# A change to a kernel

A Trainium2 kernel in Tile. Each change is traced through the code before it is run; then its result is given, and at the end why.

## The inputs

From the reference program:

~~~python
D_MODEL = 1024
BATCH = 1
SEQ = 1024
DEPTH = 1
CONV_DIM = D_MODEL
CONV_KERNEL = 31
SSM_EXPAND = 2
SSM_DIM = SSM_EXPAND * D_MODEL
SSM_HEAD_DIM = 64
SSM_HEADS = SSM_DIM // SSM_HEAD_DIM
SSM_GROUPS = 4
SSM_STATE = 128
SSM_CONV = 4
SSM_CHUNK = 128
SSM_BC = 2 * SSM_GROUPS * SSM_STATE
FFN_DIM = 2816
FFN_CONV = 3
DN_ALPHA = (2 * DEPTH) ** 0.25
DN_BETA = (8 * DEPTH) ** -0.25
LN_EPS = 1e-5
RMS_EPS = 1e-5
IN_SIZES = (2 * CONV_DIM, SSM_DIM, SSM_DIM + SSM_BC, SSM_HEADS, D_MODEL, D_MODEL)
IN_DIM = sum(IN_SIZES)
kernel_name = "hybrid_conformer_ssd_deepnorm"
_drawn_inputs = setup_inputs
def setup_inputs(seed: int = 0) -> dict:
    key = jax.random.key(seed)
    ks = jax.random.split(key, 32)
    f32 = jnp.float32
    nrm = lambda k, shape, s: (jax.random.normal(k, shape, f32) * s).astype(f32)
    gain = lambda k, shape: 1.0 + 0.05 * jax.random.normal(k, shape, f32)
    small = lambda k, shape: 0.02 * jax.random.normal(k, shape, f32)
    dt0 = jnp.exp(jax.random.uniform(ks[12], (DEPTH, SSM_HEADS), f32)
                  * (math.log(0.1) - math.log(0.001)) + math.log(0.001))
    return {
        "x": jax.random.normal(ks[0], (BATCH, SEQ, D_MODEL), f32),
        "ln_in_g": gain(ks[1], (D_MODEL,)),
        "ln_in_b": small(ks[2], (D_MODEL,)),
        "w_in": nrm(ks[3], (DEPTH, D_MODEL, IN_DIM), D_MODEL ** -0.5),
        "conv_dw_w": nrm(ks[4], (DEPTH, CONV_KERNEL, CONV_DIM), CONV_KERNEL ** -0.5),
        "conv_dw_b": small(ks[5], (DEPTH, CONV_DIM)),
        "conv_ln_g": gain(ks[6], (DEPTH, CONV_DIM)),
        "conv_ln_b": small(ks[7], (DEPTH, CONV_DIM)),
        "w_conv_out": nrm(ks[8], (DEPTH, CONV_DIM, D_MODEL), DN_BETA * CONV_DIM ** -0.5),
        "ssm_conv_w": nrm(ks[9], (DEPTH, SSM_CONV, SSM_DIM + SSM_BC), SSM_CONV ** -0.5),
        "ssm_conv_b": small(ks[10], (DEPTH, SSM_DIM + SSM_BC)),
        "ssm_dt_bias": dt0 + jnp.log(-jnp.expm1(-dt0)),
        "ssm_a_log": jnp.log(jax.random.uniform(ks[13], (DEPTH, SSM_HEADS), f32, 1.0, 16.0)),
        "ssm_d": gain(ks[14], (DEPTH, SSM_HEADS)),
        "ssm_norm_w": gain(ks[15], (DEPTH, SSM_DIM)),
        "w_ssm_out": nrm(ks[16], (DEPTH, SSM_DIM, D_MODEL), DN_BETA * SSM_DIM ** -0.5),
        "w_o": nrm(ks[17], (DEPTH, D_MODEL, D_MODEL), DN_BETA * D_MODEL ** -0.5),
        "ln1_g": gain(ks[18], (DEPTH, D_MODEL)),
        "ln1_b": small(ks[19], (DEPTH, D_MODEL)),
        "w_ffn_up": nrm(ks[20], (DEPTH, D_MODEL, 2 * FFN_DIM), DN_BETA * D_MODEL ** -0.5),
        "ffn_dw_w": nrm(ks[21], (DEPTH, FFN_CONV, 2 * FFN_DIM), FFN_CONV ** -0.5),
        "ffn_dw_b": small(ks[22], (DEPTH, 2 * FFN_DIM)),
        "w_ffn_down": nrm(ks[23], (DEPTH, FFN_DIM, D_MODEL), DN_BETA * FFN_DIM ** -0.5),
        "ln2_g": gain(ks[24], (DEPTH, D_MODEL)),
        "ln2_b": small(ks[25], (DEPTH, D_MODEL)),
    }
def setup_inputs(seed=0):
    import zlib
    import numpy as np
    out = dict(_drawn_inputs(seed))
    spreads = {}
    factors = {'ln_in_b': 2.68,
     'conv_dw_b': 8.0,
     'conv_ln_g': 8.0,
     'conv_ln_b': 43.425,
     'ssm_conv_b': 8.0,
     'ssm_d': 8.0,
     'ssm_norm_w': 6.706,
     'ln1_b': 2.833,
     'ffn_dw_b': 8.0,
     'ln2_b': 2.812}
    for name, (base, spread) in spreads.items():
        noise = np.random.default_rng([zlib.crc32(name.encode()), seed]).standard_normal(out[name].shape)
        drawn = base * np.exp(spread * noise) if base else spread * noise
        out[name] = __import__('jax').numpy.asarray(drawn.astype(out[name].dtype))
    for name, factor in factors.items():
        out[name] = (out[name] * factor).astype(out[name].dtype)
    return out
~~~

## The kernel

This version passes the check below. Parts that the changes do not touch are left out, as marked.

~~~python
from contextlib import ExitStack
import concourse.bass as bass
import concourse.tile as tile
from concourse import mybir
from concourse.masks import make_identity, make_lower_triangular, make_upper_triangular
from concourse._compat import with_exitstack
F32 = mybir.dt.float32
F32R = mybir.dt.float32r
AF = mybir.ActivationFunctionType
ALU = mybir.AluOpType
AX = mybir.AxisListType
PSUM = bass.MemoryType.PSUM
DRAM = bass.MemoryType.DRAM
P = 128
D = 1024
T = 1024
HALF = 512
KD = D // P
FF = 2816
NF = FF // P
KC = 31
HEADS = 32
GROUPS = 4
HP = 64
ALPHA = 2.0 ** 0.25
EPS = 1e-5
PC_DTB = 0
PC_CW = 1
PC_CB = PC_CW + 8 * KC
PC_LG = PC_CB + 8
PC_LB = PC_LG + 8
PC_SW = PC_LB + 8
PC_SB = PC_SW + 24 * 4
PC_FW = PC_SB + 24
PC_FB = PC_FW + 44 * 3
PC_SD = PC_FB + 44
PC_NW = PC_SD + 16
PC_N = PC_NW + 16
RW_ING, RW_INB, RW_1G, RW_1B, RW_2G, RW_2B = (i * D for i in range(6))
RW_AL = 6 * D
RW_N = RW_AL + HEADS
CT_A, CT_G, CT_X, CT_B, CT_C, CT_GA, CT_GB, CT_Z = 0, 8, 16, 32, 36, 40, 48, 56
CT_N = 72
# ... lines 44 to 59 left out
):
    nc = tc.nc
    V, A, G, TE, SY = nc.vector, nc.scalar, nc.gpsimd, nc.tensor, nc.sync
    def pool(name, bufs=1, **kw):
        return tc.tile_pool(name=name, bufs=bufs, reuse_waits="tile", **kw)
    const = ctx.enter_context(tc.tile_pool(name="const", bufs=1))
    big = ctx.enter_context(tc.tile_pool(name="big", bufs=2))
    wst = ctx.enter_context(tc.tile_pool(name="wst", bufs=3))
    wsp = ctx.enter_context(tc.tile_pool(name="wsp", bufs=3))
    dram = ctx.enter_context(tc.tile_pool(name="scr", bufs=1, space=DRAM))
    pacc = ctx.enter_context(tc.tile_pool(name="pacc", bufs=4, space=PSUM))
    psm = ctx.enter_context(tc.tile_pool(name="psm", bufs=4, space=PSUM))
    n_ps = [0]
    def bank(which):
        n_ps[0] += 1
        pl, tag = (pacc, "acc") if which else (psm, "sm")
        return pl.tile([P, 512], F32, tag=tag, name=f"{tag}{n_ps[0]}")
    ident = const.tile([P, P], F32, name="ident")
# ... lines 78 to 80 left out
    upper = statep.tile([P, P], F32, name="upper")
    make_upper_triangular(nc, upper, 1.0, diag=True)
    later = statep.tile([P, P], F32, name="later")
    make_lower_triangular(nc, later, 1.0, diag=False)
    ones = statep.tile([P, P], F32, name="ones")
    V.memset(ones, 1.0)
    mean_w = const.tile([P, P], F32, name="mean_w")
    V.memset(mean_w, 1.0 / D)
    eps = const.tile([P, 1], F32, name="eps")
    V.memset(eps, EPS)
    quads = const.tile([P, HEADS], F32, name="quads")
# ... lines 92 to 94 left out
    pc = const.tile([P, PC_N + 80], F32, name="pc")
    a_log = statep.tile([P, HEADS], F32, name="a_log")
    u_halo = statep.tile([P, 24, 3], F32, name="u_halo")
    G.memset(u_halo, 0.0)
    v_halo = statep.tile([P, 8, KC - 1], F32, name="v_halo")
    G.memset(v_halo, 0.0)
    states = [statep.tile([P, HALF], F32, name=f"state{g}") for g in range(GROUPS)]
    dts = [statep.tile([P, 4, HEADS], F32, name=n) for n in ("dtv", "wds")]
    edc = statep.tile([P, 2, 4, HEADS], F32, name="edc")
    acs = statep.tile([P, 4, HEADS], F32, name="acs")
    h_scr = [dram.tile([HALF, D], F32, name=f"h_scr{i}") for i in range(2)]
    h1_scr = dram.tile([T, D], F32, name="h1_scr")
    first_scr = [dram.tile([2, P, HALF], F32, name=f"first_scr{j}") for j in range(NF)]
    NK = NF // 2
    b11_scr = [dram.tile([P, HALF], F32, name=f"b11_scr{k}") for k in range(NK)]
    t1_scr = [dram.tile([P, HALF], F32, name=f"t1_scr{k}") for k in range(NK)]
    b2_scr, t32_scr = (
        [dram.tile([P, T], F32, name=f"{n}_scr{k}") for k in range(NK)] for n in ("b2", "t32")
    )
    acs_scr = [dram.tile([P, P], F32, name=f"acs_scr{i}") for i in range(2)]
    nrm_scr = [dram.tile([4, P], F32, name=f"nrm_scr{i}") for i in range(2 * GROUPS)]
    c_scr = [dram.tile([8, P, HALF], F32, name=f"c_scr{i}") for i in range(2)]
    g_scr = [dram.tile([8, P, HALF], F32, name=f"g_scr{i}") for i in range(2)]
    low_scr = {
        ct: dram.tile([P, D], F32, name=f"low_scr{ct}")
# ... lines 120 to 122 left out
    y_scr = [dram.tile([8, P, HALF], F32, name=f"y_scr{i}") for i in range(2)]
    def weights(src, name, keep=None, kept=None):
        with tc.high_priority(offset=4000):
            st = wst.tile([P, D], F32, tag="st", name=f"st_{name}")
            SY.dma_start(st, src)
            w = wsp.tile([P, 2, D], F32R, tag="w", name=f"w_{name}")
# ... lines 129 to 138 left out
    def col_weights(hh, ct):
        scr = low_scr.get(ct)
        return weights(
            wcol[ct], f"c{hh}_{ct}", None if hh else scr, scr if hh else None
        )
    def big_tile(name):
        return big.tile([P, 2, KD, HALF], F32R, tag="big", name=name)
    def mm3(ps, wa, xa, start, stop, more=False):
        TE.matmul(ps, wa(0), xa(0), start=start, stop=False, skip_group_check=more)
        TE.matmul(ps, wa(0), xa(1), start=False, stop=False, skip_group_check=more)
        TE.matmul(ps, wa(1), xa(0), start=False, stop=stop, skip_group_check=more)
    def project(ps, w, xs):
        for k in range(KD):
            mm3(
                ps,
                lambda i: w[:, i, k * P : (k + 1) * P],
                lambda i: xs[:, i, k, :],
                k == 0,
                k == KD - 1,
            )
    def split_to(dst, j, src):
        A.copy(dst[:, 0, j, :], src)
        V.tensor_tensor(
            out=dst[:, 1, j, :], in0=src, in1=dst[:, 0, j, :].bitcast(F32), op=ALU.subtract
        )
    def transpose_to(dst, src, t, k0, n):
        for q in range(0, n, 4):
            pt = bank(0)
            for i in range(4):
                TE.transpose(
                    pt[:, i * P : (i + 1) * P], src[:, (q + i) * P : (q + i + 1) * P], ident
                )
            pv = pt.rearrange("p (k t) -> p k t", k=4)
            hi = dst[:, 0, k0 + q : k0 + q + 4, t * P : (t + 1) * P]
            lo = dst[:, 1, k0 + q : k0 + q + 4, t * P : (t + 1) * P]
            A.copy(hi, pv)
            V.tensor_tensor(out=lo, in0=pv, in1=hi.bitcast(F32), op=ALU.subtract)
    def row(pl, start, n, name, tag=None, eng=SY):
        r = pl.tile([P, n], F32, tag=tag or name, name=name)
        eng.dma_start(r, prow[start : start + n].partition_broadcast(P))
        return r
    def ln_part(pl, t, st, q):
        V.bn_stats(out=st[:, q, :], in_=t[:, q * 512 : (q + 1) * 512])
    def ln_stats(pl, tiles, name, sts=None):
        n = len(tiles)
        mv = pl.tile([P, n, 2], F32, tag="ln_mv", bufs=2, name=f"mv_{name}")
        rs = pl.tile([P, n], F32, tag="ln_rs", bufs=2, name=f"rs_{name}")
        for i, t in enumerate(tiles):
            if sts:
                st = sts[i]
            else:
                st = pl.tile([P, 2, 6], F32, tag="ln_st", bufs=2, name=f"st_{name}{i}")
                for q in range(2):
                    ln_part(pl, t, st, q)
            V.bn_aggr(out=mv[:, i, :], in_=st)
        A.activation(out=rs, in_=mv[:, :, 1], func=AF.Sqrt, bias=eps)
        V.reciprocal(out=rs, in_=rs)
        return mv, rs
    def ln_apply(t, mv, rs, i, g, b):
        V.scalar_tensor_tensor(
            out=t, in0=t, scalar=mv[:, i, 0:1], in1=g, op0=ALU.subtract, op1=ALU.mult
        )
        V.scalar_tensor_tensor(
            out=t, in0=t, scalar=rs[:, i : i + 1], in1=b, op0=ALU.mult, op1=ALU.add
        )
    def warm(n):
        with tc.high_priority(offset=6000):
            pt = bank(0)
            for i in range(n):
                q = i % 4 * P
                TE.transpose(pt[:, q : q + P], ident, ident)
    def ln_in_first():
        hT = big_tile("hT0")
        with pool("lnin0", side="right") as pl:
            xts, gb = [], []
            for t in range(4):
                with tc.high_priority(offset=6000 if t < 2 else 3500):
                    xt = pl.tile([P, D], F32, tag="x", bufs=4, name=f"x0_{t}")
                    SY.dma_start(xt, x[t * P : (t + 1) * P, :])
                    xts.append(xt)
                    if t == 0:
                        for i, n in enumerate(("in_g", "in_b")):
                            gb.append(pl.tile([P, D], F32, name=n))
# ... lines 222 to 231 left out
    def ln_in_second(pl):
        hT = big_tile("hT1")
        gb = [pl.tile([P, D], F32, tag=tag, name=f"in1_{tag}") for tag in ("stats", "sq")]
        for i in range(2):
            G.dma_start(gb[i], gin[i])
        for t in range(4):
            xt = pl.tile([P, D], F32, tag=f"c{t}", name=f"x1_{t}")
# ... lines 239 to 244 left out
    def time_steps(pl, hh, ps):
        dtc = pl.tile([P, HALF], F32, tag="rstd", name=f"dtc{hh}")
# ... lines 247 to 258 left out
        work = pl.tile([P, 8 * P], F32, tag="m", name=f"sp{hh}")
# ... lines 260 to 297 left out
        by_head = pl.tile([P, P], F32, tag="cbm", name=f"sp_rows{hh}")
# ... lines 299 to 308 left out
    def column(hh, hT, ct):
        ps = bank(1)
        project(ps, col_weights(hh, ct), hT)
        return ps
    def dt_columns(hh, hT):
        with tc.high_priority(offset=4000):
            st = wst.tile([P, D], F32, tag="st", name=f"st_dt{hh}")
# ... lines 316 to 331 left out
    def first_columns(hh, hT, cts):
# ... lines 333 to 336 left out
        for q in range(2):
            ts = slice(q * 256, (q + 1) * 256)
            for n, (i, j) in enumerate(((0, 0), (1, 0), (0, 1))):
                for w, ps in zip(ws, pss):
                    for k in range(KD):
                        TE.matmul(
                            ps[:, ts],
                            w[:, i, k * P : (k + 1) * P],
                            hT[:, j, k, ts],
                            start=n == 0 and k == 0,
                            stop=n == 2 and k == KD - 1,
                        )
        return [dt_columns(hh, hT)] + pss
    def conv4(pl, hh, ps, j, o=None):
        u = pl.tile([P, HALF + 3], F32, tag="u", bufs=3, name=f"u{hh}_{j}")
        if o is None:
            o = pl.tile([P, HALF], F32, tag="xbc", bufs=4, name=f"xbc{hh}_{j}")
# ... lines 354 to 370 left out
    def glu(pl, hh, hT, i):
# ... lines 372 to 376 left out
        v = pl.tile([P, HALF + KC - 1], F32, tag="v", bufs=4, name=f"v{hh}_{i}")
        s = pl.tile([P, HALF], F32, tag="sig", name=f"sig{hh}_{i}")
# ... lines 379 to 384 left out
    def conv31(pl, hh, vs):
        accs = {}
        for i, v in vs:
            wc = PC_CW + i * KC
            c = statep.tile([P, HALF], F32, tag="c", bufs=2, name=f"c{hh}_{i}")
# ... lines 390 to 412 left out
    def z_gate(pl, hh, hT, g):
        zs = pl.tile([P, 4, HALF], F32, tag="zs", bufs=2, name=f"zs{hh}_{g}")
        for i in range(4):
            A.activation(out=zs[:, i, :], in_=column(hh, hT, CT_Z + 4 * g + i), func=AF.Silu)
        return zs
    def ssd_group(pl, hh, g, xT, BT, CT, zs):
        S = states[g]
        h8 = slice(8 * g, 8 * g + 8)
        def heads(t):
            return t.rearrange("p (h q) -> p h q", h=8)
        def per_head(t):
            return t.unsqueeze(2).to_broadcast([P, 8, HP])
        ssum = pl.tile([P, HALF], F32, tag="ssum", name=f"ssum{hh}_{g}")
        for c in range(4):
            nm = f"{hh}_{g}_{c}"
            cs = slice(c * P, (c + 1) * P)
            first = hh == 0 and c == 0
            last = hh == 1 and c == 3
            ab = pl.tile([P, 8, P], F32, tag="ab", name=f"ab{nm}")
            r = c * HEADS + 8 * g
# ... lines 433 to 443 left out
            m = pl.tile([P, 8, P], F32, tag="m", name=f"m{nm}")
# ... lines 445 to 453 left out
            if not first:
                ce = pl.tile([P, 8, P], F32, tag="ce", name=f"ce{nm}")
# ... lines 456 to 459 left out
            cbm = pl.tile([P, P], F32, tag="cbm", name=f"cbm{nm}")
            V.tensor_mul(cbm, pb[:, P : 2 * P], upper)
            xs = pl.tile([P, HALF], F32, tag="xs", name=f"xs{nm}")
# ... lines 463 to 465 left out
            if not last:
                xsd = pl.tile([P, HALF], F32, tag="xsd", name=f"xsd{nm}")
# ... lines 468 to 470 left out
                bt = pl.tile([P, P], F32, tag="bt", name=f"bt{nm}")
# ... lines 472 to 504 left out
            sq = pl.tile([P, 4, P], F32, tag="sq", name=f"sq{nm}")
# ... lines 506 to 508 left out
        def scaled():
            rstd = pl.tile([P, HALF], F32, tag="rstd", name=f"rstd{hh}_{g}")
            rows = pl.tile([P, P], F32, tag="rows", name=f"rows{hh}_{g}")
# ... lines 512 to 536 left out
        def parts(yT):
            ks = slice((g % 2) * 4, (g % 2) * 4 + 4)
            hi, lo = yT[:, 0, ks], yT[:, 1, ks]
            for n in (slice(0, 2), slice(2, 4)):
                A.copy(hi[:, n], xT[:, n])
                V.tensor_tensor(
                    out=lo[:, n], in0=xT[:, n], in1=hi[:, n].bitcast(F32), op=ALU.subtract
                )
        return scaled, parts
    def ssm_out_first(pl, hh, yT):
        for j in range(8):
            w = weights(wssm[j, 0], f"so{hh}_{j}")
            ps = bank(1)
            project(ps, w, yT)
            y = pl.tile([P, HALF], F32, tag="ya", bufs=2, name=f"ya{hh}_{j}")
            A.copy(y, ps)
            SY.dma_start(y_scr[hh][j], y)
    def gate_first(pl, hh, hT, js):
        for j in js:
            pg = bank(1)
            project(pg, col_weights(hh, CT_GA + j), hT)
            ga = pl.tile([P, HALF], F32, tag="ya", bufs=2, name=f"gt{hh}_{j}")
            A.activation(out=ga, in_=pg, func=AF.Sigmoid)
            SY.dma_start(g_scr[hh][j], ga)
    def mixers(hh, hT):
        pre = first_columns(hh, hT, (CT_B, CT_C, CT_X))
        with pool(f"mixers{hh}") as pl:
            time_steps(pl, hh, pre[0])
            scaled = parts = None
            for g in range(GROUPS):
                BT = conv4(pl, hh, column(hh, hT, CT_B + g) if g else pre[1], 16 + g)
                CT = conv4(pl, hh, column(hh, hT, CT_C + g) if g else pre[2], 20 + g)
                xT = pl.tile([P, 4, HALF], F32, tag="x4", bufs=2, name=f"x4_{hh}_{g}")
# ... lines 570 to 593 left out
    def combine(hh, hT, yT, accs):
        with pool(f"comb{hh}") as pl:
            mb, gbs = [], []
            def gate():
                j = len(gbs)
                pg = bank(1)
                project(pg, weights(wcol[CT_GB + j], f"gb{hh}_{j}"), hT)
                gb = pl.tile([P, HALF], F32, tag="gate", bufs=3, name=f"gb{hh}_{j}")
                A.activation(out=gb, in_=pg, func=AF.Sigmoid)
                gbs.append(gb)
            gate()
            for j in range(8):
                if j < 7:
                    gate()
                ya = pl.tile([P, HALF], F32, tag="yb", bufs=2, name=f"yb{hh}_{j}")
# ... lines 609 to 611 left out
                m = pl.tile([P, HALF], F32, tag=f"mb{j}", name=f"mb{hh}_{j}")
# ... lines 613 to 615 left out
            with tc.high_priority(offset=900):
                cs = []
                for i in range(8):
# ... lines 619 to 621 left out
                    if i % 2 == 0:
                        pair = pl.tile([P, 2, HALF], F32, tag=f"c{i // 2}", name=f"cc{hh}_{i}")
                    SY.dma_start(pair[:, i % 2, :], c_scr[hh][i])
                    cs.append(pair[:, i % 2, :])
                stats = pl.tile([P, 2, HALF], F32, tag="stats", name=f"stats{hh}")
                squares = pl.tile([P, 2, HALF], F32, tag="sq", name=f"csq{hh}")
# ... lines 628 to 646 left out
                sT = pl.tile([P, 2, KD, HALF], F32R, tag="sT", name=f"sT{hh}")
# ... lines 648 to 658 left out
            for j in range(8):
                ga = pl.tile([P, HALF], F32, tag="gate", bufs=3, name=f"gl{hh}_{j}")
# ... lines 661 to 667 left out
    def out_proj(pl, rs, hh, mixT):
# ... lines 669 to 672 left out
        sts = [pl.tile([P, 2, 6], F32, name=f"st_o{hh}_{t}") for t in range(4)]
        for q in range(2):
            pss = [bank(1) for _ in range(4)]
            for kp in range(4):
                w = weights(wo[q, kp], f"wo{hh}_{q}_{kp}")
                for t in range(4):
                    for k in range(2):
                        mm3(
                            pss[t],
                            lambda i: mixT[:, i, 2 * kp + k, t * P : (t + 1) * P],
                            lambda i: w[:, i, k * HALF : (k + 1) * HALF],
                            kp == 0 and k == 0,
                            kp == 3 and k == 1,
                        )
            for t in range(4):
# ... lines 688 to 695 left out
    def out_proj_pairs(pl, rs, mixT, g, b, done):
        for t in range(4):
            SY.dma_start(rs[t], h_scr[1][t * P : (t + 1) * P, :])
        for pair in range(2):
            ts = (2 * pair, 2 * pair + 1)
            pss = {(t, q): bank(1) for t in ts for q in range(2)}
            for kp in range(4):
                for q in range(2):
                    w = weights(wo[q, kp], f"wo1_{pair}_{q}_{kp}")
                    for t in ts:
                        for k in range(2):
                            mm3(
                                pss[t, q],
                                lambda i: mixT[:, i, 2 * kp + k, t * P : (t + 1) * P],
                                lambda i: w[:, i, k * HALF : (k + 1) * HALF],
                                kp == 0 and k == 0,
                                kp == 3 and k == 1,
                            )
            for t in ts:
# ... lines 715 to 723 left out
    def product(ps, w, xs, first):
        for k in range(4):
            mm3(
                ps,
                lambda i: w(i)[:, k * P : (k + 1) * P],
                lambda i: xs(i)[:, k, :],
                first and k == 0,
                k == 3,
                not first,
            )
    def split_pair(pl, src, name, n=D, bufs=None, tag="w"):
        w = pl.tile([P, 2, n], F32R, tag=tag, bufs=bufs, name=f"w_{name}")
        A.copy(w[:, 0, :], src)
        V.tensor_tensor(out=w[:, 1, :], in0=src, in1=w[:, 0, :].bitcast(F32), op=ALU.subtract)
        return w
    def ffn_blocks(tp, qp, mixT):
        g, b = row(tp, RW_1G, D, "ln1_g"), row(tp, RW_1B, D, "ln1_b")
        rows = [tp.tile([P, D], F32, tag="row", bufs=3, name=f"r{t}") for t in range(4)]
        for t in range(4):
            SY.dma_start(rows[t], h1_scr[t * P : (t + 1) * P, :])
        def by_channels(r):
            pv = []
            for q in range(2):
                pt = bank(0)
                for i in range(4):
                    c = (4 * q + i) * P
                    TE.transpose(pt[:, i * P : (i + 1) * P], r[:, c : c + P], ident)
                pv.append(pt.rearrange("p (k t) -> p k t", k=4))
            return pv
        def parts(dst, src):
            A.copy(dst(0), src)
            V.tensor_tensor(out=dst(1), in0=src, in1=dst(0).bitcast(F32), op=ALU.subtract)
        b1 = big_tile("h1b1")
        raw = tp.tile([P, KD, HALF], F32, name="h1raw")
# ... lines 758 to 763 left out
        sums = [qp.tile([P, 2, 4, HALF], F32R, name=f"h1s{i}") for i in (1, 2, 3)]
        rest = [tp.tile([P, D], F32, tag="row", bufs=3, name=f"r{4 + t}") for t in range(4)]
        b2, kept = [], []
        def block_sums(t):
# ... lines 768 to 771 left out
            t0, t1, t2 = (
                tp.tile([P, 4, P], F32, tag=f"ts{i}", bufs=n, name=f"ts{i}_{t}")
# ... lines 774 to 801 left out
    def up_first(qp, bl, j):
        w = weights(wup[2 * j], f"ue{j}")
        ps = bank(1)
        for q, block in enumerate(("b11", "b21")):
            product(ps, lambda i: w[:, i, q * HALF : (q + 1) * HALF], bl[block], q == 0)
            f = qp.tile([P, HALF], F32, tag="first", bufs=4, name=f"first{q}_{j}")
            A.copy(f, ps)
            A.dma_start(first_scr[j][q], f)
    def up_weights(upp, j):
        with tc.high_priority(offset=2000):
            r1, r2 = (
                wst.tile([P, D], F32, tag="st", name=f"r{n}{j}")
                if j % 2 or not j
                else upp.tile([P, D], F32, tag="raw", bufs=2, name=f"r{n}{j}")
# ... lines 816 to 820 left out
            s3 = upp.tile([P, HALF], F32, tag="s3", name=f"s3_{j}")
# ... lines 822 to 826 left out
            w10 = split_pair(wsp, r2, f"s10_{j}")
            w3 = split_pair(upp, s3, f"s3_{j}", HALF, 2)
        return w24, w10, w3
    def up_rest(upp, bl, j, before):
        w24, w10, w3 = up_weights(upp, j)
        ug, uv = (
            upp.tile([P, T + 32], F32, tag="u", bufs=3, name=f"f{n}{j}") for n in ("ug", "uv")
        )
        s = upp.tile([P, HALF], F32, tag="s", bufs=2, name=f"s{j}")
        SY.dma_start(s, first_scr[j][0])
        SY.dma_start(ug[:, 2 : 2 + HALF], first_scr[j][1])
        G.memset(ug[:, :2], 0.0)
        G.memset(uv[:, :2], 0.0)
        ps, pz = bank(0), bank(0)
        early, late = slice(2, 2 + HALF), slice(2 + HALF, 2 + T)
        seeded = j > 1
        if seeded:
            A.copy(ps, s)
        product(ps, lambda i: w24[:, i, :HALF], bl["t2"], not seeded)
        if not seeded:
            V.tensor_tensor(out=ps, in0=s, in1=ps, op=ALU.add)
        A.copy(s, ps)
        product(pz, lambda i: w3[:, i], bl["t3"], True)
        product(ps, lambda i: w10[:, i, :HALF], bl["t1"], False)
        A.copy(uv[:, late], ps)
        V.tensor_tensor(out=uv[:, late], in0=pz, in1=uv[:, late], op=ALU.subtract)
        product(pz, lambda i: w10[:, i, HALF:], bl["t4"], False)
        V.tensor_tensor(out=uv[:, early], in0=pz, in1=s, op=ALU.subtract)
        product(ps, lambda i: w24[:, i, HALF:], bl["b22"], False)
        A.copy(ug[:, late], ps)
        os = []
        j = j // 2 + j % 2 * NK
        for jj, u in ((j, ug), (NF + j, uv)):
            o = upp.tile([P, T], F32, tag="o", bufs=3, name=f"fo{jj}")
            wc = PC_FW + 3 * jj
            A.activation(
                out=o, in_=u[:, 2 : 2 + T], func=AF.Identity, scale=pc[:, wc + 2 : wc + 3]
            )
            for k in range(2):
                V.scalar_tensor_tensor(
                    out=o,
                    in0=u[:, k : k + T],
                    scalar=pc[:, wc + k : wc + k + 1],
                    in1=o,
                    op0=ALU.mult,
                    op1=ALU.add,
                )
            os.append(o)
        og, ov = os
        A.activation(out=og, in_=og, func=AF.Silu, bias=pc[:, PC_FB + j : PC_FB + j + 1])
        V.scalar_tensor_tensor(
            out=ov,
            in0=ov,
            scalar=pc[:, PC_FB + NF + j : PC_FB + NF + j + 1],
            in1=og,
            op0=ALU.add,
            op1=ALU.mult,
        )
        early, late = slice(0, HALF), slice(HALF, T)
        if j < NK:
            G.dma_start(b11_scr[j], ov[:, early])
            return ov
        G.dma_start(b2_scr[j - NK], ov)
        a, b, t = before, ov, og
        V.tensor_tensor(out=t[:, early], in0=a[:, late], in1=b[:, late], op=ALU.subtract)
        V.tensor_tensor(out=a[:, late], in0=a[:, early], in1=a[:, late], op=ALU.subtract)
        V.tensor_tensor(out=t[:, late], in0=t[:, early], in1=a[:, early], op=ALU.subtract)
        G.dma_start(t32_scr[j - NK], t)
        G.dma_start(t1_scr[j - NK], a[:, late])
    def down(upp, dp):
        LAST = 8
        X, Y = [bank(1) for _ in range(4)], [bank(0) for _ in range(4)]
        def flat_big(name):
            return big_tile(name).bitcast(F32).rearrange("p i k t -> p (i k t)")
        kept, rows = flat_big("c3"), flat_big("rows")
        c3 = [kept[:, k * HALF : (k + 1) * HALF] for k in range(NK)]
        c4 = [dp.tile([P, HALF], F32, name=f"c4_{k}") for k in range(NK - 1)]
        c4.append(upp.tile([P, HALF], F32, tag="s3", name="c4_last"))
        rs = [rows[:, t * D : (t + 1) * D] for t in range(8)]
        sts = [dp.tile([P, 2, 6], F32, name=f"st_f{t}") for t in range(8)]
        g, b = (dp.tile([P, D], F32, name=n) for n in ("ln2_g", "ln2_b"))
        def load_rows():
            for t in range(8):
                G.dma_start(rs[t], h1_scr[t * P : (t + 1) * P, :])
            for r, start in ((g, RW_2G), (b, RW_2B)):
                G.dma_start(r, prow[start : start + D].partition_broadcast(P))
        E, L = slice(0, HALF), slice(HALF, D)
        def add(dst, x, y):
            V.tensor_tensor(out=dst, in0=x, in1=y, op=ALU.add)
        n_steps, n_raw, n_other = 0, 0, 0
        def raw(name):
            nonlocal n_raw
            n_raw += 1
            pl, tag, bufs = ((wst, "st", 3), (upp, "raw", 2))[n_raw % 5 in (1, 3)]
            return pl.tile([P, D], F32, tag=tag, bufs=bufs, name=f"{name}_{n_raw}")
        last = []
        def load(p, k):
            nonlocal n_steps, n_other
            a11, a21, a12, a22 = (wdown[h * NK + k, :, cs] for h in range(2) for cs in (E, L))
            x = (
                b11_scr[k],
                b2_scr[k][:, E],
                t32_scr[k][:, L],
                t32_scr[k][:, E],
                t1_scr[k],
                b2_scr[k][:, E],
                b2_scr[k][:, L],
            )[p]
            with tc.high_priority(offset=4000):
                st = raw("dr")
                w_st = st[:, E]
                SY.dma_start(st[:, L], x)
                w_of = (a11, a12, a22, None, a21, a22, None)[p]
                if w_of is not None:
                    SY.dma_start(w_st, w_of)
                o_of = (a21, a22, None, None, a22, t32_scr[k][:, L], None)[p]
                if o_of is not None:
                    n_other += 1
                    pl, tag = ((dp, "other"), (upp, "s"))[n_other % 2]
                    other = pl.tile([P, HALF], F32, tag=tag, bufs=2, name=f"do{p}_{k}")
                    G.dma_start(other, o_of)
                if p < 2:
                    add((c3, c4)[p][k], w_st, other)
                elif p == 2:
                    add(w_st, w_st, c3[k])
                elif p == 3:
                    w_st = c3[k]
                    add(c4[k], c4[k], c3[k])
                elif p == 4:
                    add(w_st, w_st, other)
                elif p == 5:
                    add(st[:, L], st[:, L], other)
                else:
                    w_st = c4[k]
                if p == 6 and k >= NK - 4:
                    if not last:
                        last.append(big_tile("last").rearrange("p i k t -> p (i k t)"))
                    w = last[0][:, (k - NK + 4) * 2 * D : (k - NK + 5) * 2 * D]
                    w = w.rearrange("p (i n) -> p i n", i=2)
                else:
                    own = n_steps % 2 and n_steps > 2
                    w = (dp if own else wsp).tile(
                        [P, 2, D], F32R, tag="w", bufs=3, name=f"w_dn{p}_{k}"
                    )
                cuts = ((slice(0, D), st),) if w_st is not c3[k] and w_st is not c4[k] else (
                    (E, w_st), (L, st[:, L])
                )
                for cs, src in cuts:
                    A.copy(w[:, 0, cs], src)
                    V.tensor_tensor(
                        out=w[:, 1, cs], in0=src, in1=w[:, 0, cs].bitcast(F32), op=ALU.subtract
                    )
            n_steps += 1
            return w
        def block(ps, w, t, first, k):
            mm3(
                ps,
                lambda i: w[:, i, HALF + t * P : HALF + (t + 1) * P],
                lambda i: w[:, i, :HALF],
                first and k == 0,
                k == NK - 1,
                not first,
            )
        def own(ps, r, cs, op):
            V.scalar_tensor_tensor(out=r[:, cs], in0=r[:, cs], scalar=ALPHA, in1=ps, op0=ALU.mult, op1=op)
        def more(ps, r, cs, op):
            V.tensor_tensor(out=r[:, cs], in0=r[:, cs], in1=ps, op=op)
        def one(t):
            own(X[t], rs[t], E, ALU.add)
        def two(t):
            more(Y[t], rs[t], E, ALU.add)
            ln_part(dp, rs[t], sts[t], 0)
        def six(t):
            own(X[t], rs[t], L, ALU.subtract)
        def seven(t):
            own(Y[t], rs[4 + t], L, ALU.add)
        def five(t):
            more(X[t], rs[4 + t], L, ALU.subtract)
            ln_part(dp, rs[4 + t], sts[4 + t], 1)
        def four(t):
            more(Y[t], rs[t], L, ALU.add)
            ln_part(dp, rs[t], sts[t], 1)
            ln_out(upp, t, rs[t], g, b, sts[t])
        def three(t):
            own(X[t], rs[4 + t], E, ALU.add)
            ln_part(dp, rs[4 + t], sts[4 + t], 0)
            ln_out(upp, 4 + t, rs[4 + t], g, b, sts[4 + t])
        products = (
            (X, True, one),
            (Y, True, two),
            (X, False, six),
            (Y, True, seven),
            (X, False, five),
            (Y, False, four),
            (X, False, three),
        )
        for p, (banks, first, then) in enumerate(products):
            end = NK - LAST if p == 6 else NK
            for k in range(end):
                w = load(p, k)
                for t in range(4):
                    block(banks[t], w, t, first, k)
            if p == 0:
                load_rows()
            ws = {k: load(p, k) for k in range(end, NK)}
            for t in range(4):
                for k in ws:
                    block(banks[t], ws[k], t, first, k)
                then(t)
    def ln_out(dp, t, r, g, b, st):
        with tc.high_priority(offset=200 if t == 7 else 0):
            mv, rstd = ln_stats(dp, [r], f"f{t}", [st])
            halves = [slice(q * HALF, (q + 1) * HALF) for q in range(2)]
            for cs in halves:
                ln_apply(r[:, cs], mv, rstd, 0, g[:, cs], b[:, cs])
                SY.dma_start(out[t * P : (t + 1) * P, cs], r[:, cs])
    warm(75)
    hT = ln_in_first()
    yT, accs = mixers(0, hT)
    mixT, hT = combine(0, hT, yT, accs)
    with pool("rows0") as pl:
        rs = [pl.tile([P, D], F32, name=f"r0_{t}") for t in range(4)]
        out_proj(pl, rs, 0, mixT)
        for t in range(4):
            SY.dma_start(h1_scr[t * P : (t + 1) * P, :], rs[t])
    yT, accs = mixers(1, hT)
    mixT, _ = combine(1, hT, yT, accs)
    state_stack.close()
    ffn_stack = ExitStack()
    qp = ffn_stack.enter_context(pool("ffq", side="right"))
    with pool("trans") as tp:
        bl = ffn_blocks(tp, qp, mixT)
    n_first = 0
    def firsts_to(n):
        nonlocal n_first
        while n_first < min(n, NF):
            up_first(qp, bl, n_first)
            n_first += 1
    LEAD = 8
    firsts_to(LEAD)
    upp = ctx.enter_context(pool("up"))
    before = None
    for j in range(NF):
        firsts_to(LEAD + (j + 1) * (NF - LEAD) // (NF - 1))
        before = up_rest(upp, bl, j, before)
    ffn_stack.close()
    dp = ctx.enter_context(pool("down", side="right"))
    down(upp, dp)
_OUT = "out_0_dram"
def _pack(inputs):
    import numpy as np
    a = {k: np.asarray(v) for k, v in inputs.items()}
    def cols(w):
        n = w.shape[1] // P
        return w.reshape(w.shape[0] // P, P, n, P).transpose(2, 1, 0, 3)
    def flat(w):
        return np.ascontiguousarray(w).reshape(*w.shape[:-2], w.shape[-2] * w.shape[-1])
    w_in = a["w_in"][0]
    o = np.cumsum([0, D, D, 2 * D, 2 * D, 512, 512, HEADS, D, D])
    part = [w_in[:, o[i] : o[i + 1]] for i in range(9)]
    ca, cg, cz, cx, cb, cc, cdt, cga, cgb = part
    wcol = np.concatenate([flat(cols(w)) for w in (ca, cg, cx, cb, cc, cga, cgb, cz)])
    def rows(w, n):
        kt = w.shape[0] // P
        return flat(w.reshape(kt // 2, 2, P, n, HALF).transpose(3, 0, 2, 1, 4))
    def chan(v):
        return v.reshape(*v.shape[:-1], v.shape[-1] // P, P)
    def taps(w):
        c = chan(w)
        return c.transpose(2, 1, 0).reshape(P, -1)
    dtb = np.concatenate([a["ssm_dt_bias"][0], np.zeros(P - HEADS, np.float32)])[:, None]
    pcol = np.concatenate(
        [
            dtb,
            taps(a["conv_dw_w"][0]),
            chan(a["conv_dw_b"][0]).T,
            chan(a["conv_ln_g"][0]).T,
            chan(a["conv_ln_b"][0]).T,
            taps(a["ssm_conv_w"][0]),
            chan(a["ssm_conv_b"][0]).T,
            taps(a["ffn_dw_w"][0]),
            chan(a["ffn_dw_b"][0]).T,
            chan(np.repeat(a["ssm_d"][0], HP)).T,
            chan(a["ssm_norm_w"][0]).T,
        ],
        axis=1,
    )
    prow = np.concatenate(
        [
            a["ln_in_g"],
            a["ln_in_b"],
            a["ln1_g"][0],
            a["ln1_b"][0],
            a["ln2_g"][0],
            a["ln2_b"][0],
            a["ssm_a_log"][0],
        ]
    )
    wssm = cols(a["w_ssm_out"][0])
    wssm = flat(wssm.reshape(8, P, 2, 8, P).transpose(0, 2, 1, 3, 4))
    up_order = [i * NF + h * (NF // 2) + k for k in range(NF // 2) for h in range(2) for i in range(2)]
    packed = {
        "x": a["x"][0],
        "wcol": wcol,
        "wdt": cdt.reshape(KD, P, HEADS).transpose(1, 0, 2),
        "wconv": flat(cols(a["w_conv_out"][0])),
        "wssm": wssm,
        "wo": rows(a["w_o"][0], 2),
        "wup": flat(cols(a["w_ffn_up"][0]))[up_order],
        "wdown": a["w_ffn_down"][0].reshape(NF, P, D),
        "pcol": pcol,
        "prow": prow,
        "gin": np.stack([np.broadcast_to(a[n], (P, D)) for n in ("ln_in_g", "ln_in_b")]),
    }
    return {k: np.ascontiguousarray(v) for k, v in packed.items()}
def kernel(**inputs):
    import concourse.bacc as bacc
    from concourse.bass_utils import run_bass_kernel_spmd
    arrays = _pack(inputs)
    nc = bacc.Bacc("TRN2", target_bir_lowering=False, num_devices=1)
    args = [
        nc.dram_tensor(k, v.shape, mybir.dt.from_np(v.dtype), kind="ExternalInput").ap()
        for k, v in arrays.items()
    ]
    args.append(nc.dram_tensor(_OUT, (T, D), F32, kind="ExternalOutput").ap())
    with tile.TileContext(nc, schedule_with_timeline_sim=True) as tc:
        kernel_body(tc, *args)
    r = run_bass_kernel_spmd(nc, [arrays], core_ids=[0])
    return r.results[0][_OUT].reshape(1, T, D)
~~~

## The check

Each version is built for the chip and then run in the instruction-level simulator with its race detector on. The run must end, and the outputs must be finite and agree with the reference within bounds. A version can fail by a data race, a semaphore race, a deadlock, NaN or inf, wrong values, a read of memory that it has not written, or a refusal by the build. The simulator fills memory that was never written with NaN and refuses most reads of bytes that still belong to an earlier tile. Tile gives a tile its slot at its first write; tiles of one tag take their slots in the order in which the code first writes them, while other ready work may be reordered; a deadlock over slots is found when the kernel is built. The race detector takes semaphore waits and drains, with what follows from them, as order. Queue order serves between TensorE's matmuls and transposes, except in the row-tile case below; on another engine it does not order a compute instruction's write after an earlier compute instruction's read, whatever the distance. It also counts as data races, when nothing orders them, two engines on one PSUM bank and 32-partition quadrant, reads included; two matmuls from different row tiles of one tiling mode into one bank and quadrant; and two Pool instructions in which different Q7 cores both read or both write the same 16 partitions, the cores being counted from each operand's start partition. A wait on an engine's compute instruction covers its earlier compute instructions. Most reads of SBUF or PSUM bytes last written under another tensor's name are refused, padding included.

## Change 1, to the kernel above

~~~diff
--- before.py
+++ after.py
@@ -1024,10 +1024,10 @@
             end = NK - LAST if p == 6 else NK
             for k in range(end):
                 w = load(p, k)
+                if p == 1 and k == 2:
+                    load_rows()
                 for t in range(4):
                     block(banks[t], w, t, first, k)
-            if p == 0:
-                load_rows()
             ws = {k: load(p, k) for k in range(end, NK)}
             for t in range(4):
                 for k in ws:
~~~

### Trace

1. The diff has two hunks, both in `down`, in the loop over `products`.
 - Added: `if p == 1 and k == 2: load_rows()`, between `w = load(p, k)` and the four `block` calls. It touches `rs[0..7]` (views of the tile `rows`, pool `big`, tag `big`), `g` and `b` (pool `dp`), read from `h1_scr` and `prow`, on the Pool DMA queue.
 - Removed: `if p == 0: load_rows()`, which stood after the k loop and before `ws = {...}`. No shape, tag or semaphore line changes.

2. What `load_rows` writes. It issues `G.dma_start(rs[t], h1_scr[t * P : (t + 1) * P, :])` for t = 0..7, then `g` and `b`. `rs = [rows[:, t * D : (t + 1) * D] for t in range(8)]`, and `rows = flat_big("rows")` is a `[P, 2, KD, HALF]` tile: 2·8·512 = 8192 fp32 columns, so rs[0] is columns 0..1023 and rs[7] is 7168..8191. Those DMAs are the only printed loads of `rows`; every other printed access to `rs` is an update by `own` or `more`, or the normalisation.

3. First trip, p = 0: `(banks, first, then) = (X, True, one)`. NK = 22 // 2 = 11. `end = NK - LAST if p == 6 else NK` gives 11, so k runs 0..10 and each trip issues four `block` calls into X[0..3]. Before the change `load_rows()` came next. Now the condition is false on every trip, since p is 0. `ws = {k: load(p, k) for k in range(11, 11)}` is empty. Then, for t = 0..3, the inner loop is empty and `then(t)` runs `one(t)`.

4. Does `one` need the rows? `own(X[t], rs[t], E, ALU.add)` issues `V.scalar_tensor_tensor(out=r[:, cs], in0=r[:, cs], scalar=ALPHA, in1=ps, ...)`. Its `in0` is `rs[t][:, 0:512]`. For t = 0 that is columns 0..511 of `rows`. In trace order no instruction has written them under the name `rows`; the first `load_rows` comes in p = 1 at k = 2, after all four `one` calls. This suspicion does not close.

5. Could the scheduler put the DMA first? Dependencies follow the order in which the code writes the accesses: the DMA into rs[t] comes after the read and write by `one(t)`, so it is a write after read and write after write and must wait for them. Nothing lets it move ahead. The instruction in `one` is therefore the first write of these bytes of `rows` as well as a read of them.

6. What lies under those bytes? Pool `big` has bufs=2. Earlier tiles of the tag include `hT0`, `hT1` and `h1b1`, and `c3` takes a slot in p = 0 through `add((c3, c4)[p][k], w_st, other)`. The slot given to `rows` was used before by an earlier tile. Its bytes were last written under that tile's name, and such a read is refused. Had they been untouched, they would be NaN; earlier tiles of a two-slot tag make the first case the one to expect.

7. The later trips, briefly. At p = 1, k = 2 the DMAs overwrite rs[0..3], first halves included, which would throw away the sums that `one` left there. p = 1 ends with `two(t)`, `more(Y[t], rs[t], E, ALU.add)`, now on rows lacking ALPHA and the X product. So even if the read were tolerated, the values in columns 0..511 of the first 512 output rows would be wrong. For p = 2 to 6, `six`, `seven`, `five`, `four` and `three` read rows after the load, so those reads find h1 data; `g` and `b` are first read in `four`, p = 5, after their load.

8. New neighbours of the moved DMAs. On the Pool queue they now sit after the `other` loads of p = 1, k = 2 and before those of k = 3. `rows` and the `other` tiles are different bytes, and the sources `h1_scr` and `prow` are only read here. That place closes without trouble; space does not change, as no tile is added or resized.

9. Weighing: the read in `one(0)` precedes the load of `rs[0]` on every schedule, in p = 0. The overwritten sums come later, in p = 1. The forecast is a refused read of bytes that `rows` has not written and that hold an earlier `big` tile's data; a refusal by the build for the same read, or wrong values, is the lesser possibility.

Verdict before the run: it reads memory that it has not written, or goes out of bounds (chance of passing: 2 in 100).

### Result

The version read memory that it had not written, or went out of bounds.

~~~text
RuntimeError: Attempt to read data for sbuf tensor rows_14233 (id: 1402) accessed memory that's potentially conflicting with
  - h1b2_11029 (line 145, id: 1064)
~~~

## Trying a fix

Steps 4 to 6 found this fault: `rows_14233` (id 1402) is the tensor read, and `h1b2_11029` (id 1064, line 145) is the earlier owner of those bytes. `one` must follow the load, so it moves to p = 1, k = 2, which keeps the later load.

~~~diff
--- before.py
+++ after.py
@@ -1013,5 +1013,5 @@
             ln_out(upp, 4 + t, rs[4 + t], g, b, sts[4 + t])
         products = (
-            (X, True, one),
+            (X, True, lambda t: None),
             (Y, True, two),
             (X, False, six),
@@ -1027,4 +1027,6 @@
                 if p == 1 and k == 2:
                     load_rows()
+                    for t in range(4):
+                        one(t)
                 for t in range(4):
                     block(banks[t], w, t, first, k)
~~~

Each `one(t)` now reads loaded rows, and no later load overwrites its sums. X must survive longer, but p = 1 writes only Y, and p = 2, which accumulates into X, comes after `one`. `two` still follows at the end of p = 1. No tile or byte is added, and the tag `big` keeps the order `c3`, `rows`, `last`. A slot deadlock from the shifted order is the small remaining risk. Chance of passing: 92 in 100.

The patched version passed the check.

The run confirms the order load, `one`, `two`, and shows no slot deadlock; the patched version was not run on a chip. This cures the fault and keeps the load's new place. It gives up running `one` at the end of p = 0. The forecast's "X must survive longer" is false: `(X, False, six)` accumulates on those sums, so X had to keep them until p = 2 in any case.

## Why change 1 failed

The deciding rule, that most reads of bytes last written under another tensor's name are refused, comes from the stated check and the message. Before the change, `load_rows()` stood ahead of `then(t)` in p = 0, so the loads were the first writes of `rows` and `one` waited for them.

A chip would be harmed too, by the code alone: `one` would compute on stale bytes, and the later DMA would overwrite its result, losing the X product and the `ALPHA` factor. Not run on a chip.

The trace in hindsight. The forecast was right. Step 4 decided it, by finding that `one` reads `rs[t]` before any load; step 6 named the refused read of an earlier tile's bytes. Steps 3 and 5 hold. Step 6 listed earlier tiles without `h1b2`, whose allocation is likely in left-out lines. The second fault, in step 7, is absent from the patched version, where `one` runs after the load. Step 7 understates its reach: `ln_out` normalises over both halves of a row, so wrong sums in columns 0..511 would also change columns 512..1023. Step 1 is false in "The diff has two hunks": it has one hunk, with one addition and one removal, which does not touch the forecast. Step 2 is false in "every other printed access": `ln_out` also reads `rs` to store it to `out`. Step 8 gives a place that holds only in the order of the code: `load` issues its DMAs under `tc.high_priority(offset=4000)`, so the `other` load of k = 3 may be issued before the row loads. Neither touches the forecast.

To carry over. When a load is moved later across loop trips, find the first consumer of each loaded tile, including callbacks such as `then(t)` at the end of the trip it left, and check that it still comes after the load.
